# A change to a kernel

A Trainium2 kernel in raw Bass for eight cores. Each change is traced through the code before it is run; then its result is given, and at the end why.

## The reference

~~~python
import jax, jax.numpy as jnp
from jax import lax
import numpy as np
D_MODEL = 1024
BATCH = 32
SEQ = 2048
DEPTH = 2
N_Q_HEADS = 8
N_KV_HEADS = 2
HEAD_DIM = 64
WINDOW = 128
ATTN_BLOCK = 128
ATTN_WIDTH = N_Q_HEADS * HEAD_DIM
KV_WIDTH = N_KV_HEADS * HEAD_DIM
CONV_WIDTH = D_MODEL - ATTN_WIDTH
CONV_KERNEL = 31
IN0_WIDTH = ATTN_WIDTH + 2 * KV_WIDTH + 2 * CONV_WIDTH
POOL_WINDOWS = (2, 4, 8, 16)
POOL_WIDTH = D_MODEL // 2
POOL_GROUP = POOL_WIDTH // len(POOL_WINDOWS)
SGU_WIDTH = D_MODEL - POOL_WIDTH
SGU_HEADS = 4
SGU_HEAD_DIM = SGU_WIDTH // SGU_HEADS
SGU_CHUNK = 128
IN1_WIDTH = POOL_WIDTH + 2 * SGU_WIDTH
D_FF = -(-(8 * D_MODEL) // (3 * 256)) * 256
N_EVEN = (DEPTH + 1) // 2
N_ODD = DEPTH // 2
EPS = 1e-5
kernel_name = "hybrid_swa_conformer_pool_sgu"
def rms_norm(x, g):
    xf = x.astype(jnp.float32)
    y = xf * lax.rsqrt(jnp.mean(xf * xf, axis=-1, keepdims=True) + EPS)
    return (y * g.astype(jnp.float32)).astype(x.dtype)
def layer_norm(x, g, b):
    xf = x.astype(jnp.float32)
    mu = jnp.mean(xf, axis=-1, keepdims=True)
    var = jnp.mean(jnp.square(xf - mu), axis=-1, keepdims=True)
    y = (xf - mu) * lax.rsqrt(var + EPS)
    return (y * g.astype(jnp.float32) + b.astype(jnp.float32)).astype(x.dtype)
def sliding_window_attention(q, k, v, sinks):
    B, S = q.shape[0], q.shape[1]
    nb = S // ATTN_BLOCK
    G = N_Q_HEADS // N_KV_HEADS
    qb = q.reshape(B, nb, ATTN_BLOCK, N_KV_HEADS, G, HEAD_DIM)
    kb = k.reshape(B, nb, ATTN_BLOCK, N_KV_HEADS, HEAD_DIM)
    vb = v.reshape(B, nb, ATTN_BLOCK, N_KV_HEADS, HEAD_DIM)
    def with_prev(t):
        prev = jnp.pad(t, ((0, 0), (1, 0), (0, 0), (0, 0), (0, 0)))[:, :-1]
        return jnp.concatenate([prev, t], axis=2)
    kw, vw = with_prev(kb), with_prev(vb)
    logits = jnp.einsum('bnqkgd,bnskd->bnkgqs', qb, kw).astype(jnp.float32) * (HEAD_DIM ** -0.5)
    qi = jnp.arange(ATTN_BLOCK)[:, None]
    r = jnp.arange(2 * ATTN_BLOCK)[None, :]
    dist = qi + ATTN_BLOCK - r
    band = (dist >= 0) & (dist < WINDOW)
    key_pos = jnp.arange(nb)[:, None, None] * ATTN_BLOCK + r[None] - ATTN_BLOCK
    mask = band[None] & (key_pos >= 0)
    logits = jnp.where(mask[None, :, None, None], logits, -jnp.inf)
    sink = sinks.astype(jnp.float32).reshape(1, 1, N_KV_HEADS, G, 1, 1)
    m = jnp.maximum(jnp.max(logits, axis=-1, keepdims=True), sink)
    p = jnp.exp(logits - m)
    probs = p / (jnp.sum(p, axis=-1, keepdims=True) + jnp.exp(sink - m))
    out = jnp.einsum('bnkgqs,bnskd->bnqkgd', probs.astype(v.dtype), vw)
    return out.reshape(B, S, ATTN_WIDTH)
def conformer_conv(c, conv_w, conv_b, ln_g, ln_b):
    a, gate = jnp.split(c, 2, axis=-1)
    h = a * jax.nn.sigmoid(gate)
    h = lax.conv_general_dilated(
        h, conv_w[:, None, :].astype(h.dtype), window_strides=(1,),
        padding=[(CONV_KERNEL - 1, 0)],
        dimension_numbers=('NWC', 'WIO', 'NWC'),
        feature_group_count=CONV_WIDTH) + conv_b
    h = layer_norm(h, ln_g, ln_b)
    return jax.nn.silu(h)
def multiscale_pool(z, w_pool, scale):
    S = z.shape[1]
    zf = z.astype(jnp.float32)
    cs = jnp.cumsum(zf, axis=1)
    t = jnp.arange(S)
    outs = []
    for g, w in enumerate(POOL_WINDOWS):
        lo, hi = g * POOL_GROUP, (g + 1) * POOL_GROUP
        c = cs[..., lo:hi]
        prev = jnp.pad(c, ((0, 0), (w, 0), (0, 0)))[:, :S]
        cnt = jnp.minimum(t + 1, w).astype(jnp.float32)[:, None]
        pooled = (c - prev) / cnt - zf[..., lo:hi]
        outs.append(jnp.einsum('bsc,cd->bsd', pooled.astype(z.dtype), w_pool[g]))
    return jnp.concatenate(outs, axis=-1) * scale
def chunked_spatial_gating(z, ln_g, ln_b, w_s, b_s):
    B, S = z.shape[0], z.shape[1]
    u, v = jnp.split(jax.nn.gelu(z), 2, axis=-1)
    v = layer_norm(v, ln_g, ln_b)
    nc = S // SGU_CHUNK
    vc = v.reshape(B, nc, SGU_CHUNK, SGU_HEADS, SGU_HEAD_DIM)
    causal = jnp.tril(jnp.ones((SGU_CHUNK, SGU_CHUNK), dtype=bool))
    w = jnp.where(causal[None], w_s, jnp.zeros_like(w_s))
    mixed = jnp.einsum('gts,bcsgh->bctgh', w, vc) + b_s.T[None, None, :, :, None]
    return u * mixed.reshape(B, S, SGU_WIDTH)
def swiglu(h, w_gate, w_up, w_down):
    return (jax.nn.silu(h @ w_gate) * (h @ w_up)) @ w_down
def setup_inputs(seed: int = 0) -> dict:
    key = jax.random.key(seed)
    ks = jax.random.split(key, 24)
    f32 = jnp.float32
    def nrm(k, shape, s):
        return jax.random.normal(k, shape, f32) * s
    def gain(k, shape):
        return 1.0 + 0.02 * jax.random.normal(k, shape, f32)
    return {
        'x': jax.random.normal(ks[0], (BATCH, SEQ, D_MODEL), f32),
        'mix_norm': gain(ks[1], (DEPTH, D_MODEL)),
        'a_w_in': nrm(ks[2], (N_EVEN, D_MODEL, IN0_WIDTH), D_MODEL ** -0.5),
        'a_b_in': nrm(ks[3], (N_EVEN, IN0_WIDTH), 0.02),
        'a_sinks': nrm(ks[4], (N_EVEN, N_Q_HEADS), 1.0),
        'a_conv_w': nrm(ks[5], (N_EVEN, CONV_KERNEL, CONV_WIDTH), CONV_KERNEL ** -0.5),
        'a_conv_b': nrm(ks[6], (N_EVEN, CONV_WIDTH), 0.02),
        'a_cln_g': gain(ks[7], (N_EVEN, CONV_WIDTH)),
        'a_cln_b': nrm(ks[8], (N_EVEN, CONV_WIDTH), 0.02),
        'a_w_out': nrm(ks[9], (N_EVEN, D_MODEL, D_MODEL), D_MODEL ** -0.5),
        'c_w_in': nrm(ks[10], (N_ODD, D_MODEL, IN1_WIDTH), D_MODEL ** -0.5),
        'c_w_pool': nrm(ks[11], (N_ODD, len(POOL_WINDOWS), POOL_GROUP, POOL_GROUP), POOL_GROUP ** -0.5),
        'c_pool_scale': gain(ks[12], (N_ODD, POOL_WIDTH)),
        'c_sln_g': gain(ks[13], (N_ODD, SGU_WIDTH)),
        'c_sln_b': nrm(ks[14], (N_ODD, SGU_WIDTH), 0.02),
        'c_w_s': nrm(ks[15], (N_ODD, SGU_HEADS, SGU_CHUNK, SGU_CHUNK), SGU_CHUNK ** -0.5),
        'c_b_s': gain(ks[16], (N_ODD, SGU_HEADS, SGU_CHUNK)),
        'c_w_out': nrm(ks[17], (N_ODD, D_MODEL, D_MODEL), D_MODEL ** -0.5),
        'ffn_norm': gain(ks[18], (DEPTH, D_MODEL)),
        'ffn_w_gate': nrm(ks[19], (DEPTH, D_MODEL, D_FF), D_MODEL ** -0.5),
        'ffn_w_up': nrm(ks[20], (DEPTH, D_MODEL, D_FF), D_MODEL ** -0.5),
        'ffn_w_down': nrm(ks[21], (DEPTH, D_FF, D_MODEL), D_FF ** -0.5),
        'final_norm': gain(ks[22], (D_MODEL,)),
    }
def reference(x, mix_norm, a_w_in, a_b_in, a_sinks, a_conv_w, a_conv_b, a_cln_g, a_cln_b, a_w_out,
              c_w_in, c_w_pool, c_pool_scale, c_sln_g, c_sln_b, c_w_s, c_b_s, c_w_out,
              ffn_norm, ffn_w_gate, ffn_w_up, ffn_w_down, final_norm):
    B, S = x.shape[0], x.shape[1]
    h = x
    for i in range(DEPTH):
        j = i // 2
        hn = rms_norm(h, mix_norm[i])
        if i % 2 == 0:
            z = hn @ a_w_in[j] + a_b_in[j]
            q = z[..., :ATTN_WIDTH].reshape(B, S, N_Q_HEADS, HEAD_DIM)
            k = z[..., ATTN_WIDTH:ATTN_WIDTH + KV_WIDTH].reshape(B, S, N_KV_HEADS, HEAD_DIM)
            v = z[..., ATTN_WIDTH + KV_WIDTH:ATTN_WIDTH + 2 * KV_WIDTH].reshape(B, S, N_KV_HEADS, HEAD_DIM)
            c = z[..., ATTN_WIDTH + 2 * KV_WIDTH:]
            attn = sliding_window_attention(q, k, v, a_sinks[j])
            conv = conformer_conv(c, a_conv_w[j], a_conv_b[j], a_cln_g[j], a_cln_b[j])
            h = h + jnp.concatenate([attn, conv], axis=-1) @ a_w_out[j]
        else:
            z = hn @ c_w_in[j]
            pool = multiscale_pool(z[..., :POOL_WIDTH], c_w_pool[j], c_pool_scale[j])
            sgu = chunked_spatial_gating(z[..., POOL_WIDTH:], c_sln_g[j], c_sln_b[j], c_w_s[j], c_b_s[j])
            h = h + jnp.concatenate([pool, sgu], axis=-1) @ c_w_out[j]
        h = h + swiglu(rms_norm(h, ffn_norm[i]), ffn_w_gate[i], ffn_w_up[i], ffn_w_down[i])
    return rms_norm(h, final_norm)
~~~

## The kernel

This version passes the check below. Parts that the changes do not touch are left out, as marked.

~~~python
import numpy as np
import concourse.bass as bass
import concourse.mybir as mybir
from concourse.bass_utils import run_bass_kernel_spmd
F32 = mybir.dt.float32
BF = mybir.dt.bfloat16
AF = mybir.ActivationFunctionType
ALU = mybir.AluOpType
AX = mybir.AxisListType
NCORES = 8
D = 1024
KD = 8
NF = 22
ST = 512
NB = 4
EPS = 1e-5
SLAB = 4096
RF = 5
RM = 2
NDIAG = 32
LOOK = 6
PE_MARGIN = 0.8
NDSEM = 8
C_GMIX0, C_GMIX1, C_GFFN0, C_GFFN1 = 0, 8, 16, 24
C_BIN = 32
C_CONVW = 46
C_CONVB = 170
C_CLNG = 174
C_CLNB = 178
C_PSCALE = 182
C_SINK = 186
C_SLNG = 194
NCOL = 198
K_IDENT = 0
K_MASK = 128
K_TRIL = 640
K_POOL = 768
NCST = 768 + 1536
B_SLNB, B_BV, B_GFIN = 0, 512, 640
NBC = 1664
def _esize(dt):
    return 2 if dt == BF else 4
class Op:
    __slots__ = ("id", "stream", "emit", "deps", "sig", "cnt", "dma", "dsem", "dval", "tag", "cost", "lat", "succ",
                 "nrem", "ready", "fin", "table", "prio")
class Prog:
    STREAMS = ("pe", "act", "dve", "pool", "sp")
    def __init__(self):
        self.nc = bass.Bass("TRN2", target_bir_lowering=False)
        self.ops = []
        self.streams = {s: [] for s in self.STREAMS}
        self.track = {}
        self.ndma = {s: 0 for s in self.STREAMS}
        self.dma_ops = {s: [] for s in self.STREAMS}
        self.out_dmas = []
        self.tag = "M"
        self.ranks = (0.0, 0.0)
        self.frozen = set()
        self.pebuf = []
    @staticmethod
    def _rng(ap):
        t = ap.tensor
        es = _esize(ap.dtype)
        dims = ap.ap
        space = str(ap.space)
        if "DRAM" in space.upper() or "HBM" in space.upper():
            lo = ap.offset
            ext = 0
            for (stp, cnt) in dims:
                ext += (cnt - 1) * abs(stp)
            return (t.name, lo * es, (lo + ext + 1) * es, 0, 128, 0, 0, 0)
        pstep, pcnt = dims[0]
        p0 = ap.start_partition()
# ... lines 74 to 77 left out
        if "PSUM" in space.upper():
            b0 = (lo * es) // 2048
            b1 = ((lo + ext + 1) * es + 2047) // 2048
            return ("~psum", b0 * 2048, b1 * 2048, 0, 128, 0, 0, 0)
        S = a = L = 0
        free = [(abs(stp), cnt) for (stp, cnt) in dims[1:] if cnt > 1 and stp != 0]
        if len(free) > 1:
            big = max(stp for stp, cnt in free)
            inner = sum((cnt - 1) * stp for stp, cnt in free if stp < big) + 1
            if inner < big and (lo % big) + inner <= big:
                S, a, L = big * es, (lo % big) * es, inner * es
        return (t.name, lo * es, (lo + ext + 1) * es, p0, p0 + pcnt, S, a, L)
    @staticmethod
    def _hit(r, lo, hi, p0, p1, S, a, L):
        if not (r[0] < hi and lo < r[1] and r[2] < p1 and p0 < r[3]):
            return False
        rS, ra, rL = r[7]
        if S and rS:
# ... lines 96 to 98 left out
        if S or rS:
            if S:
                s_, x0, xl, c0, c1 = S, a, L, r[0], r[1]
            else:
                s_, x0, xl, c0, c1 = rS, ra, rL, lo, hi
            m = c0 % s_
            n = c1 - c0
            if m + n <= s_:
                return x0 < m + n and m < x0 + xl
        return True
    @staticmethod
    def _covers(lo, hi, p0, p1, S, a, L, r):
        if not (lo <= r[0] and r[1] <= hi and p0 <= r[2] and r[3] <= p1):
            return False
        if not S:
            return True
        rS, ra, rL = r[7]
        if rS == S:
            return a <= ra and ra + rL <= a + L
        m = r[0] % S
        return a <= m and m + (r[1] - r[0]) <= a + L
    def pe(self, item, reads, write, cost):
        self.pebuf.append((item, reads, write, cost))
# ... lines 122 to 134 left out
        def emit(e, buf=buf):
            first = None
            ins = None
            for it, rd, w, c in buf:
                ins = it(e)
            return ins
        self.add("pe", emit, rr=reads, ww=writes, cost=sum(c for _, _, _, c in buf))
    def add(self, stream, emit, reads=(), writes=(), dma=False, is_out=False, cost=0.1, lat=0.0, table=None, rr=None,
            ww=None):
        if stream != "pe":
            self.flush()
        op = Op()
        op.id = len(self.ops)
        op.stream = stream
        op.emit = emit
        op.deps = set()
        op.sig = False
        op.cnt = 0
        op.dma = dma
        op.dsem = None
        op.dval = 0
        op.tag = self.tag
        op.prio = self.ranks[0] if stream == "pe" else self.ranks[1]
        op.cost = cost
        op.lat = lat
        op.table = table
        if dma:
            n = self.ndma[stream]
            self.ndma[stream] = n + 1
            op.dsem = n % NDSEM
            op.dval = 16 * (n // NDSEM + 1)
            if n >= NDSEM:
                op.deps.add(self.dma_ops[stream][n - NDSEM].id)
            self.dma_ops[stream].append(op)
            if is_out:
                self.out_dmas.append(op)
        if rr is None:
            rr = [self._rng(a) for a in reads if a is not None]
            ww = [self._rng(a) for a in writes if a is not None]
        for (name, lo, hi, p0, p1, S, a, L) in rr:
            excl = name == "~psum"
            for rec in self.track.get(name, ()):
                if (rec[5] or (excl and rec[6][0] != stream)) and self._hit(rec, lo, hi, p0, p1, S, a, L):
                    op.deps.add(rec[4])
        for (name, lo, hi, p0, p1, S, a, L) in ww:
            assert name not in self.frozen or stream == "pool", name
            for rec in self.track.get(name, ()):
                if self._hit(rec, lo, hi, p0, p1, S, a, L):
                    op.deps.add(rec[4])
        op.deps.discard(op.id)
        ekey = (stream, dma and op.id)
        for (name, lo, hi, p0, p1, S, a, L) in ww:
            lst = self.track.setdefault(name, [])
            lst[:] = [r for r in lst if not self._covers(lo, hi, p0, p1, S, a, L, r)]
            lst.append((lo, hi, p0, p1, op.id, True, ekey, (S, a, L)))
        for (name, lo, hi, p0, p1, S, a, L) in rr:
            if name in self.frozen:
                continue
            lst = self.track.setdefault(name, [])
            lst.append((lo, hi, p0, p1, op.id, False, ekey, (S, a, L)))
        self.ops.append(op)
        return op
    SEM = 0.12
    def schedule(self):
        ops = self.ops
        for op in ops:
            op.succ = []
            op.nrem = len(op.deps)
            op.ready = 0.0
            op.fin = None
        for op in ops:
            for d in op.deps:
                ops[d].succ.append(op)
        free = {s: 0.0 for s in self.STREAMS}
        cand = {s: [] for s in self.STREAMS}
        order = {s: [] for s in self.STREAMS}
        table = [None]
        dfree = [0.0]
        for op in ops:
            if op.nrem == 0:
                cand[op.stream].append(op)
        left = len(ops)
        while left:
            best = None
            bt = 0.0
            for s in self.STREAMS:
                c = cand[s]
                if not c:
                    continue
                t = min(o.ready for o in c)
                if t < free[s]:
                    t = free[s]
                if best is None or t < bt:
                    best, bt = s, t
            c = cand[best]
            pick = None
            for o in c:
                if o.ready <= bt and (pick is None or (o.prio, o.id) < (pick.prio, pick.id)):
                    pick = o
            c.remove(pick)
            dur = pick.cost
            if pick.table is not None and pick.table != "any":
                if table[0] is None or table[0] not in pick.table:
                    dur += 1.28
                    table[0] = pick.table[0]
                elif len(pick.table) == 1:
                    table[0] = pick.table[0]
            if pick.dma:
                st = max(dfree[0], bt)
                dfree[0] = st + dur
                pick.fin = st + dur + pick.lat
                free[best] = bt + 0.1
            else:
                free[best] = bt + dur
                pick.fin = bt + dur + pick.lat
            order[best].append(pick)
            left -= 1
            for o in pick.succ:
                if o.stream == best and not pick.dma:
                    r = pick.fin if best != "pe" else bt + dur
                else:
                    r = pick.fin + self.SEM + (PE_MARGIN if o.stream == "pe" else 0.0)
                if r > o.ready:
                    o.ready = r
                o.nrem -= 1
                if o.nrem == 0:
                    cand[o.stream].append(o)
        self.streams = order
        return max(free.values())
    def emit_all(self, block, sems, dsems):
        self.flush()
        self.model_end = self.schedule()
        ops = self.ops
        for op in ops:
            for d in op.deps:
                dop = ops[d]
                if not dop.dma:
                    if dop.stream == "pe" and op.stream == "pe" and not op.dma:
                        continue
                    dop.sig = True
        for s in self.STREAMS:
            c = 0
            for op in self.streams[s]:
                if (not op.dma) and op.sig:
                    c += 1
                    op.cnt = c
        nwaits = {s: 0 for s in self.STREAMS}
        def run_stream(s, eng):
            seen = {}
            for op in self.streams[s]:
                waits = {}
                for d in op.deps:
                    dop = ops[d]
                    if dop.dma:
                        key = ("d", dop.stream, dop.dsem)
                        val = dop.dval
                    else:
                        if dop.stream == "pe" and s == "pe" and not op.dma:
                            continue
                        key = ("c", dop.stream)
                        val = dop.cnt
                    if waits.get(key, 0) < val:
                        waits[key] = val
                for key, val in waits.items():
                    if seen.get(key, 0) >= val:
                        continue
                    seen[key] = val
                    sem = dsems[key[1]][key[2]] if key[0] == "d" else sems[key[1]]
                    eng.wait_ge(sem, val)
                    nwaits[s] += 1
                ins = op.emit(eng)
                if op.dma:
                    ins.then_inc(dsems[s][op.dsem], 16)
                elif op.sig:
                    ins.then_inc(sems[s], 1)
            if s == "sp":
                fin = {}
                for op in self.out_dmas:
                    key = (op.stream, op.dsem)
                    fin[key] = max(fin.get(key, 0), op.dval)
                for (st_, di), val in fin.items():
                    eng.wait_ge(dsems[st_][di], val)
        @block.tensor
        def _(e):
            run_stream("pe", e)
        @block.scalar
        def _(e):
            run_stream("act", e)
        @block.vector
        def _(e):
            run_stream("dve", e)
        @block.gpsimd
        def _(e):
            run_stream("pool", e)
        @block.sync
        def _(e):
            run_stream("sp", e)
        self.nwaits = nwaits
def perm_q():
    idx = np.zeros(512, dtype=np.int64)
    for c in range(4):
        for half in range(2):
            for d in range(64):
                idx[c * 128 + half * 64 + d] = (half * 4 + c) * 64 + d
    return idx
def perm_in0():
    pq = perm_q()
    cols = list(pq) + list(range(512, 768))
    for cc in range(4):
        cols += list(range(768 + cc * 128, 768 + (cc + 1) * 128))
        cols += list(range(1280 + cc * 128, 1280 + (cc + 1) * 128))
    return np.array(cols, dtype=np.int64)
def host_consts():
# ... lines 348 to 353 left out
    NEG = -30000.0
# ... lines 355 to 362 left out
        prev = np.where((t + 128 - s) < w, 1.0 / w, 0.0)
# ... lines 364 to 369 left out
def slab_list():
    out = [("in0", j) for j in range(4)] + [("out0", j) for j in range(2)]
    out += [("gu0", j) for j in range(11)] + [("dn0", j) for j in range(6)]
    out += [("in1", j) for j in range(3)] + [("out1", j) for j in range(2)]
    out += [("gu1", j) for j in range(11)] + [("dn1", j) for j in range(6)]
    return out
DNF = ((0, 8), (8, 16), (16, 22))
def slab_width(key):
    nm, j = key
    if nm == "in0" and j == 3:
        return 8 * 256
    if nm.startswith("dn"):
        lo, hi = DNF[j % 3]
        return (hi - lo) * 512
    return SLAB
def pack_slabs(a_w_in, a_w_out, c_w_in, c_w_out, wg, wu, wd):
    keys = slab_list()
    wsrc = np.zeros((len(keys), 128, SLAB), dtype=np.float32)
    rows = lambda w: w.reshape(-1, 128, w.shape[1]).transpose(1, 0, 2)
    for i, (nm, j) in enumerate(keys):
# ... lines 390 to 402 left out
        else:
            l = int(nm[2])
            half, part = divmod(j, 3)
            lo, hi = DNF[part]
            blk = rows(wd[l][lo * 128:hi * 128, half * 512:(half + 1) * 512])
        n = slab_width((nm, j))
        wsrc[i, :, :n] = blk.reshape(128, n)
# ... lines 410 to 452 left out
def build(nseq, seqlen, dbg=None):
    pg = Prog()
    nc = pg.nc
    nst_seq = seqlen // ST
    ntiles = nseq * nst_seq
    keys = slab_list()
    kidx = {k: i for i, k in enumerate(keys)}
    dram_in = lambda name, shape: nc.dram_tensor(name, shape, F32, kind="ExternalInput").ap()
    x = dram_in("x", [nseq, seqlen, D])
    wsrc = dram_in("wsrc", [len(keys), 128, SLAB])
    cols_d = dram_in("cols", [128, NCOL])
    rows_d = dram_in("rows", [1, 512])
# ... lines 465 to 468 left out
    out = nc.dram_tensor("out", [nseq, seqlen, D], F32, kind="ExternalOutput").ap()
    wscr = nc.dram_tensor("wscr", [len(keys), 128, SLAB], BF).ap()
    import contextlib
    es = contextlib.ExitStack()
    with es:
        sb = lambda name, shape, dt: es.enter_context(nc.sbuf_tensor(name, shape, dt))
# ... lines 475 to 480 left out
        bvb = sb("bvb", [128, 128], F32)
        gfin = sb("gfin", [128, 1024], F32)
        sgb = sb("sgb", [128, 4, 128], F32)
        poolm = sb("poolm", [128, 12, 128], BF)
        wpool_b = sb("wpool_b", [128, 4, 128], BF)
        wst_b = sb("wst_b", [128, 4, 128], BF)
        col_eps = sb("col_eps", [128, 1], F32)
        col_mh = sb("col_mh", [128, 1], F32)
        stat = sb("stat", [128, 6, 16], F32)
        small = sb("small", [128, 2, 32], F32)
        vsm = sb("vsm", [128, 4, 16], F32)
        diagbuf = sb("diagbuf", [128, NDIAG, 128], BF)
        ringF = sb("ringF", [128, RF, SLAB], BF)
        ringM = sb("ringM", [128, RM, SLAB], BF)
        h = [sb("h%d" % i, [128, NB, D], F32) for i in range(3)]
        hnT_F = sb("hnTF", [128, NB, KD, 128], BF)
        hnT_M = sb("hnTM", [128, NB, KD, 128], BF)
        hnrow = [sb("hnr%d" % i, [128, D], BF) for i in range(2)]
        sqj = sb("sqj", [128, 512], BF)
        actb = sb("actb", [128, NF, ST], BF)
        th = [sb("th%d" % i, [128, ST], F32) for i in range(2)]
        kT = sb("kT", [128, 128 + ST], BF)
        vtok = sb("vtok", [128, 1 + NB, 128], BF)
        glu = sb("glu", [128, 4, 30 + ST], BF)
        zprev = sb("zprev", [128, 512], BF)
        catA = sb("catA", [128, NB, 4, 128], BF)
        catB = sb("catB", [128, 4, ST], BF)
        arena = sb("arena", [128, 8 * 1024], BF)
        psum = es.enter_context(nc.psum_tensor("psum", [128, 8, 512], F32))
        sems = {s: es.enter_context(nc.semaphore("sem_" + s)) for s in Prog.STREAMS}
        dsems = {s: [es.enter_context(nc.semaphore("dsem_%s%d" % (s, i))) for i in range(NDSEM)]
                 for s in ("sp", "pool", "act")}
        block = es.enter_context(nc.Block())
        KB = 1024
        def view(t, off_b, nelem, dt):
            o = off_b // 2
            n = nelem * _esize(dt) // 2
            v = t[:, o:o + n]
            return v if dt == BF else v.bitcast(dt)
        hm_flat = hnT_M[:].rearrange("p b k t -> p (b k t)")
        ab_flat = actb[:].rearrange("p f t -> p (f t)")
        Sm = view(arena, 0, 1024, F32).rearrange("p (g s) -> p g s", s=256)
        gl_th = view(arena, 0, 512, F32)
        gl_a = view(arena, 2 * KB, 512, F32)
        Pn = view(arena, 4 * KB, 1024, BF).rearrange("p (g s) -> p g s", s=256)
        PT = view(arena, 6 * KB, 1024, BF).rearrange("p (a c) -> p a c", c=512)
        cv = view(arena, 8 * KB, 2048, F32).rearrange("p (c t) -> p c t", t=ST)
        cvb = view(hm_flat, 0, 2048, BF).rearrange("p (c t) -> p c t", t=ST)
        cvq = view(hm_flat, 4 * KB, 2048, BF).rearrange("p (c t) -> p c t", t=ST)
        rst = view(hm_flat, 0, 512, F32)
        ztok = view(arena, 0, 2048, BF).rearrange("p (b c) -> p b c", c=512)
        vg = [view(arena, 4 * KB + i * 2 * KB, 512, F32) for i in range(2)]
        vln = view(arena, 8 * KB, 2048, BF).rearrange("p (b c) -> p b c", c=512)
        sgt = [view(arena, 12 * KB + i * 2 * KB, 512, F32) for i in range(2)]
        uT = catB
        cstg = view(ab_flat, 0, 1536, F32)
        wsf = view(ab_flat, 8 * KB, 512, F32).rearrange("p (g t) -> p g t", t=128)
        wpf = view(ab_flat, 10 * KB, 512, F32).rearrange("p (g t) -> p g t", t=128)
        slnb = view(ab_flat, 12 * KB, 512, F32)
        rowf = view(ab_flat, 14 * KB, 512, F32)[0:1, :]
        onef = view(ab_flat, 16 * KB, 128, F32)[0:1, :]
        trilf = view(ab_flat, 17 * KB, 128, F32)
        FROZEN = ("cols_s", "nsink", "hbg", "identb", "mask2", "onesm_b", "bvb", "gfin", "sgb", "poolm", "wpool_b",
                  "wst_b", "col_eps", "col_mh", "wscr")
        def fsz(ap):
            n = 1
            for stp, c in ap.ap[1:]:
                n *= c
            return n
        def insb(ap):
            return "PSUM" not in str(ap.space).upper()
        def mm(o, lhsT, rhs, start, stop):
            n = fsz(o)
            c = max(n, 64) / 2400.0 + 0.003
            if lhsT.dtype == F32:
                c *= 4
            pg.pe(lambda e: e.matmul(o, lhsT=lhsT, rhs=rhs, start=start, stop=stop), [lhsT, rhs], o, c)
        def tr(o, in_, idn):
            pg.pe(lambda e: e.transpose(o, in_, idn), [in_, idn], o, 0.057)
        TABS = {"Tanh": ("exp", "silu", "gelu"), "Exp": ("exp",), "Silu": ("silu",), "Gelu_apprx_tanh": ("gelu",),
                "Sqrt": ("sqrt",)}
        def act(o, in_, func, bias=None, scale=None, accum=None):
            kw = {}
            rd = [in_]
            if bias is not None:
                kw["bias"] = bias
                if not isinstance(bias, float):
                    rd.append(bias)
            if scale is not None:
                kw["scale"] = scale
                if not isinstance(scale, float):
                    rd.append(scale)
            wr = [o]
            c = 0.17 + fsz(o) * 0.00083
            if accum is not None:
                kw["accum_out"] = accum
                wr.append(accum)
                c += 0.1
            tab = TABS.get(str(func).split(".")[-1], "any")
            pg.add("act", lambda e: e.activation(out=o, in_=in_, func=func, **kw), reads=rd, writes=wr, cost=c,
                   table=tab)
        def vcost(o, ins, fast):
            n = fsz(o)
            k = 0.00104
            if fast and insb(o) and all(insb(a) for a in ins):
                k *= 0.5
            return 0.15 + n * k
        def tt(o, a, b, op, eng="dve"):
            c = vcost(o, [a, b], o.dtype == BF and a.dtype == BF and b.dtype == BF)
            if eng == "pool":
                c = 0.15 + fsz(o) * 0.0022
            pg.add(eng, lambda e: e.tensor_tensor(out=o, in0=a, in1=b, op=op), reads=[a, b], writes=[o], cost=c)
        def ts(o, a, s1, op0, s2=None, op1=None, eng="dve"):
# ... lines 594 to 598 left out
            c = vcost(o, [a], True)
            if eng == "pool":
                c = 0.08 + fsz(o) * 0.0023
            if op1 is None:
# ... lines 603 to 607 left out
        def stt(o, a, s, b, op0, op1):
            rd = [a, b]
            if not isinstance(s, float):
                rd.append(s)
            pg.add("dve", lambda e: e.scalar_tensor_tensor(out=o, in0=a, scalar=s, in1=b, op0=op0, op1=op1),
                   reads=rd, writes=[o], cost=vcost(o, [a, b], False))
        def cp(o, a, eng="dve"):
            if eng == "act":
                pg.add("act", lambda e: e.activation(out=o, in_=a, func=AF.Copy), reads=[a], writes=[o],
                       cost=0.17 + fsz(o) * 0.00083, table="any")
            else:
                c = vcost(o, [a], True) if eng == "dve" else 0.15 + fsz(o) * 0.0015
                pg.add(eng, lambda e: e.tensor_copy(out=o, in_=a), reads=[a], writes=[o], cost=c)
        def memset(o, val, eng="dve"):
            pg.add(eng, lambda e: e.memset(o, val), reads=[], writes=[o], cost=0.1 + fsz(o) * 0.0005)
        def recip(o, a):
            pg.add("dve", lambda e: e.reciprocal(out=o, in_=a), reads=[a], writes=[o], cost=0.15 + fsz(o) * 0.0064)
        def reduce_max(o, a):
            pg.add("dve", lambda e: e.tensor_reduce(out=o, in_=a, axis=AX.X, op=ALU.max), reads=[a], writes=[o],
                   cost=0.15 + fsz(a) * 0.00104)
        def dma(o, in_, q="sp", rd_track=True, is_out=False, kind="ld"):
            reads = [in_] if rd_track else []
            n = 4 if o.dtype == F32 else 2
            for stp, c in o.ap:
                n *= c
            rate = 0.114e6 if kind == "cast" else 0.29e6
            pg.add(q, lambda e: e.dma_start(out=o, in_=in_), reads=reads, writes=[o], dma=True, is_out=is_out,
                   cost=n / rate, lat=2.5)
        def col(c):
            return cols[:, c:c + 1]
        bank = lambda b: psum[:, b, :]
        bankb = lambda b: psum[:, b, :].bitcast(BF)
        BF_ = (0, 1, 2)
        BM_ = (3, 4, 5, 6, 7)
        rr = {"f": 0, "m": 0}
        def fbank():
            rr["f"] += 1
            return BF_[rr["f"] % len(BF_)]
        def mbank():
            rr["m"] += 1
            return BM_[rr["m"] % len(BM_)]
        conv_state = {"n": 0}
        def conv_to(n):
            while conv_state["n"] < min(n, len(keys)):
                i = conv_state["n"]
                conv_state["n"] = i + 1
                w = slab_width(keys[i])
                dma(wscr[i, :, 0:w], wsrc[i, :, 0:w], q="pool", rd_track=False, kind="cast")
        class Ring:
            def __init__(self, buf, slots):
                self.buf = buf
                self.slots = slots
                self.seq = []
                self.loaded = 0
                self.used = 0
                self.freed = 0
            def fill(self):
                while self.loaded < min(self.freed + self.slots, len(self.seq)):
                    q = self.loaded
                    self.loaded = q + 1
                    key = self.seq[q]
                    i = kidx[key]
                    conv_to(i + 1 + LOOK)
                    w = slab_width(key)
                    dma(self.buf[:, q % self.slots, 0:w], wscr[i, :, 0:w], q="sp")
            def take(self, key):
                q = self.used
                assert self.seq[q] == key, (self.seq[q], key)
                assert q < self.loaded
                self.used = q + 1
                return self.buf[:, q % self.slots, :]
            def free(self):
                self.freed += 1
                self.fill()
        rF = Ring(ringF, RF)
        rM = Ring(ringM, RM)
        dma(cols[:], cols_d, rd_track=False)
        dma(cstg[:, 0:768], cst_d[:, 0:768], rd_track=False)
        for t_ in range(min(3, ntiles)):
            s_, st_ = divmod(t_, nst_seq)
            if t_ == 0:
                dma(h[0][:], x[s_, st_ * ST:(st_ + 1) * ST, :].rearrange("(b p) d -> p b d", p=128), rd_track=False)
        dma(wsf, wst_d, rd_track=False)
        dma(wpf, wpool_d, rd_track=False)
        dma(slnb, bc_d[:, B_SLNB:B_SLNB + 512], rd_track=False)
        dma(bvb[:], bc_d[:, B_BV:B_BV + 128], rd_track=False)
        dma(gfin[:], bc_d[:, B_GFIN:B_GFIN + 1024], rd_track=False)
        dma(rowf, rows_d, rd_track=False)
        conv_to(LOOK)
        cp(identb[:], cstg[:, K_IDENT:K_IDENT + 128])
        cp(mask2[:], cstg[:, K_MASK:K_MASK + 512].rearrange("p (a s) -> p a s", s=256))
        cp(trilf, cstg[:, K_TRIL:K_TRIL + 128])
        dma(cstg[:], cst_d[:, K_POOL:K_POOL + 1536], rd_track=False)
        memset(onesm_b[:], 1.0 / 512.0)
        memset(onef, 1.0)
        memset(col_eps[:], EPS)
        memset(col_mh[:], -0.5)
        memset(kT[:, 0:128], 0.0)
        memset(vtok[:, 0, :], 0.0)
        memset(zprev[:], 0.0)
        ts(nsink[:], cols[:, C_SINK:C_SINK + 8], -1.0, ALU.mult)
        for cc in range(4):
            ts(hbg[:, cc:cc + 1], col(C_BIN + 7 + 2 * cc), 0.5, ALU.mult)
        for g in range(4):
            tt(wsf[:, g, :], wsf[:, g, :], trilf, ALU.mult)
        cp(wst_b[:], wsf)
        cp(wpool_b[:], wpf)
        cp(poolm[:], cstg[:].rearrange("p (m t) -> p m t", t=128))
        bk0 = mbank()
        for g in range(4):
            o_ = psum[:, bk0, g * 128:(g + 1) * 128]
            mm(o_, slnb[:, g * 128:(g + 1) * 128], wsf[:, g, :], True, False)
            mm(o_, onef, rowf[:, g * 128:(g + 1) * 128], False, True)
        cp(sgb[:], bank(bk0).rearrange("p (g t) -> p g t", t=128))
        pg.flush()
        pg.frozen = set(FROZEN)
        def load_x(ti):
            if ti >= ntiles:
                return
            s_, st_ = divmod(ti, nst_seq)
            dma(h[ti % 3][:], x[s_, st_ * ST:(st_ + 1) * ST, :].rearrange("(b p) d -> p b d", p=128), rd_track=False)
        S_A, S_F0, S_C, S_F1, S_FIN, S_C2 = range(6)
        def ss(stg, half, b):
            return stat[:, stg, half * 4 + b:half * 4 + b + 1]
        def rstd(stg, b):
            return stat[:, stg, 8 + b:9 + b]
        def pow_rstd(stg, b):
            pg.add("pool", lambda e, o=rstd(stg, b): e.tensor_tensor(out=o, in0=o, in1=col_mh[:], op=ALU.pow),
                   reads=[rstd(stg, b), col_mh[:]], writes=[rstd(stg, b)], cost=0.5)
        def resid(hh, b, half, src_bank, stg, half_scale):
            hs = hh[:, b, half * 512:(half + 1) * 512]
            if half_scale:
                stt(hs, bank(src_bank), 0.5, hs, ALU.mult, ALU.add)
            else:
                tt(hs, bank(src_bank), hs, ALU.add)
            act(sqj[:], hs, AF.Square, scale=1.0 / 32.0, accum=ss(stg, half, b))
            if half == 1:
                stt(rstd(stg, b), ss(stg, 1, b), EPS, ss(stg, 0, b), ALU.add, ALU.add)
                pow_rstd(stg, b)
        def n_scale(hh, stg, b):
            act(hnrow[b % 2][:], hh[:, b, :], AF.Copy, scale=rstd(stg, b))
        def n_tr(stg, b, gcol, dst):
            bk = mbank()
            pv = bankb(bk).rearrange("p (k t) -> p k t", t=128)
            for k in range(KD):
                tr(pv[:, k, :], hnrow[b % 2][:, k * 128:(k + 1) * 128], identb[:])
            g_ = cols[:, gcol:gcol + 8].unsqueeze(2).broadcast_to([128, 8, 128])
            tt(dst[:, b, :, :], pv, g_, ALU.mult)
        MM = 216
        def norm_items(hh, stg, gcol, dst):
            it = []
            it.append((lambda: (n_scale(hh, stg, 0), n_scale(hh, stg, 1)), 0, 2500))
            it.append((lambda: n_tr(stg, 0, gcol, dst), 2 * MM, 500))
            it.append((lambda: (n_scale(hh, stg, 2), n_tr(stg, 1, gcol, dst)), 2 * MM, 500))
            it.append((lambda: (n_scale(hh, stg, 3), n_tr(stg, 2, gcol, dst)), 2 * MM, 2000))
            it.append((lambda: n_tr(stg, 3, gcol, dst), 2 * MM, 2500))
            return it
        def out_items(hh, lhs, nm, stg, gcol, dst):
            it = []
            box = {}
            def grp(half, b):
                if b == 0:
                    box["w"] = rM.take((nm, half)).rearrange("p (k c) -> p k c", c=512)
                w = box["w"]
                bk = mbank()
                for k in range(KD):
                    mm(bank(bk), lhs(k, b), w[:, k, :], k == 0, k == KD - 1)
                resid(hh, b, half, bk, stg, False)
                if b == NB - 1:
                    rM.free()
            for half in range(2):
                for b in range(NB):
                    it.append((lambda half=half, b=b: grp(half, b), 8 * MM, 1500))
                    if half == 1 and b == 2:
                        it.append((lambda: n_scale(hh, stg, 0), 0, 0))
                    if half == 1 and b == 3:
                        it.append((lambda: n_scale(hh, stg, 1), 0, 500))
                        it.append((lambda: n_tr(stg, 0, gcol, dst), 2 * MM, 500))
            it.append((lambda: (n_scale(hh, stg, 2), n_tr(stg, 1, gcol, dst)), 2 * MM, 1500))
            it.append((lambda: (n_scale(hh, stg, 3), n_tr(stg, 2, gcol, dst)), 2 * MM, 2500))
            it.append((lambda: n_tr(stg, 3, gcol, dst), 2 * MM, 1500))
            return it
        dstate = {"i": 0}
        def gen_diag(cc):
            slots = []
            for j in range(31):
                dslot = dstate["i"] % NDIAG
                dstate["i"] += 1
                ts(diagbuf[:, dslot, :], identb[:], col(C_CONVW + cc * 31 + j), ALU.mult, 0.5, ALU.mult, eng="pool")
                slots.append(dslot)
            return slots
        def A_items(ti):
            s_, st_ = divmod(ti, nst_seq)
            first = st_ == 0
            hh = h[ti % 3]
            hT = hnT_M
            it = []
            def stats(b):
                act(hnrow[b % 2][:], hh[:, b, :], AF.Square, scale=1.0 / 32.0, accum=ss(S_A, 0, b))
                ts(rstd(S_A, b), ss(S_A, 0, b), EPS, ALU.add)
                pow_rstd(S_A, b)
            def start():
                if first:
                    memset(glu[:, :, 0:30], 0.0)
                else:
                    cp(kT[:, 0:128], kT[:, ST:ST + 128], eng="pool")
                    cp(vtok[:, 0, :], vtok[:, NB, :], eng="pool")
                    cp(glu[:, :, 0:30], glu[:, :, ST:ST + 30], eng="pool")
                for b in range(NB):
                    stats(b)
            it.append((start, 0, 4000))
            it += norm_items(hh, S_A, C_GMIX0, hT)
            box = {}
            def take(j):
                wid = 512 if j < 3 else 256
                box["w"] = rM.take(("in0", j))[:, 0:8 * wid].rearrange("p (k c) -> p k c", c=wid)
            def chan(bk, c0):
                w = box["w"]
                for k in range(KD):
                    mm(bank(bk).rearrange("p (b t) -> p b t", t=128), w[:, k, c0:c0 + 128], hT[:, :, k, :],
                       k == 0, k == KD - 1)
            def q_(c):
                if c == 0:
                    take(0)
                bk = mbank()
                chan(bk, c * 128)
                act(catA[:, :, c, :], bank(bk).rearrange("p (b t) -> p b t", t=128), AF.Identity, bias=col(C_BIN + c))
                if c == 3:
                    rM.free()
                    take(1)
            def k_():
                bk = mbank()
                chan(bk, 0)
                act(kT[:, 128:128 + ST], bank(bk), AF.Identity, bias=col(C_BIN + 4))
            def v_():
                bk = mbank()
                w = box["w"]
                for b in range(NB):
                    for k in range(KD):
                        mm(psum[:, bk, b * 128:(b + 1) * 128], hT[:, b, k, :], w[:, k, 128:256], k == 0, k == KD - 1)
                tt(vtok[:, 1:1 + NB, :], bank(bk).rearrange("p (b c) -> p b c", c=128),
                   bvb[:].unsqueeze(1).broadcast_to([128, NB, 128]), ALU.add)
            def ga(cc):
                bk = mbank()
                chan(bk, {0: 256, 1: 0, 2: 256, 3: 0}[cc])
                act(gl_a, bank(bk), AF.Identity, bias=col(C_BIN + 6 + 2 * cc))
            def gg(cc):
                bk = mbank()
                chan(bk, {0: 384, 1: 128, 2: 384, 3: 128}[cc])
                act(gl_th, bank(bk), AF.Tanh, bias=hbg[:, cc:cc + 1], scale=0.5)
                stt(glu[:, cc, 30:30 + ST], gl_th, 1.0, gl_a, ALU.add, ALU.mult)
                if cc in (0, 2):
                    rM.free()
                    take(2 if cc == 0 else 3)
                if cc == 3:
                    rM.free()
# ... lines 864 to 871 left out
            B_T, B_O, B_CV = 5, 6, 7
            dsl = {}
            def conv(cc, part):
                if part == 0:
                    dsl[cc] = gen_diag(cc)
                for j in (range(0, 16) if part == 0 else range(16, 31)):
                    mm(bank(B_CV), diagbuf[:, dsl[cc][j], :], glu[:, cc, j:j + ST], j == 0, j == 30)
                if part == 1:
                    act(cv[:, cc, :], bank(B_CV), AF.Identity, bias=col(C_CONVB + cc))
                    act(cvb[:, cc, :], bank(B_CV), AF.Identity, bias=col(C_CONVB + cc))
                    act(cvq[:, cc, :], bank(B_CV), AF.Square, bias=col(C_CONVB + cc))
            def ln1():
                for cc in range(4):
                    mm(bank(B_CV), onesm_b[:], cvb[:, cc, :], cc == 0, cc == 3)
                for cc in range(4):
                    mm(bank(B_T), onesm_b[:], cvq[:, cc, :], cc == 0, cc == 3)
                act(rst, bank(B_CV), AF.Square)
                tt(rst, bank(B_T), rst, ALU.subtract)
                act(rst, rst, AF.Sqrt, bias=col_eps[:], scale=1.0)
                recip(rst, rst)
            def ln2(cc):
                tt(cv[:, cc, :], cv[:, cc, :], bank(B_CV), ALU.subtract)
                stt(cv[:, cc, :], cv[:, cc, :], col(C_CLNG + cc), rst, ALU.mult, ALU.mult)
                act(catB[:, cc, :], cv[:, cc, :], AF.Silu, bias=col(C_CLNB + cc))
# ... lines 896 to 907 left out
            def att_E(p):
                so = small[:, p % 2, :]
                for g in range(4):
                    act(Sm[:, g, :], Sm[:, g, :], AF.Exp, bias=so[:, 4 + g:5 + g], scale=0.125,
                        accum=so[:, 16 + g:17 + g])
                act(so[:, 12:16], so[:, 8:12], AF.Exp)
                tt(so[:, 16:20], so[:, 16:20], so[:, 12:16], ALU.add)
                recip(so[:, 20:24], so[:, 16:20])
                for g in range(4):
                    ts(Pn[:, g, :], Sm[:, g, :], so[:, 20 + g:21 + g], ALU.mult)
            def att_T(p):
                PTp = bankb(B_T).rearrange("p (a g q) -> p a g q", g=4, q=128)
                for a in range(2):
                    for g in range(4):
                        tr(PTp[:, a, g, :], Pn[:, g, a * 128:(a + 1) * 128], identb[:])
                cp(PT[:], bankb(B_T).rearrange("p (a c) -> p a c", c=512), eng="act")
            def att_PV(p):
                b, kv = divmod(p, 2)
                ph = kv * 64
                for a in range(2):
                    mm(psum[ph:ph + 64, B_O, :], vtok[:, b + a, ph:ph + 64], PT[:, a, :], a == 0, a == 1)
                if kv == 1:
                    cp(catA[:, b, :, :], bank(B_O).rearrange("p (g q) -> p g q", q=128), eng="act")
# ... lines 931 to 936 left out
            NP = 2 * NB
# ... lines 938 to 952 left out
            return it
        def C_items(ti):
            s_, st_ = divmod(ti, nst_seq)
            first = st_ == 0
# ... lines 957 to 960 left out
            def take(j):
                box["w"] = rM.take(("in1", j)).rearrange("p (k c) -> p k c", c=512)
            def tok(bk, b):
                for k in range(KD):
                    mm(bank(bk), hT[:, b, k, :], box["w"][:, k, :], k == 0, k == KD - 1)
            def z_(b):
                if b == 0:
                    take(0)
                bk = mbank()
                tok(bk, b)
                cp(ztok[:, b, :], bank(bk), eng=("act" if b % 2 else "dve"))
                if b == NB - 1:
                    rM.free()
                    take(1)
# ... lines 975 to 990 left out
            def vn_(b):
                ts(vln[:, b, :], vg[b % 2], vsm[:, b, 6:7], ALU.subtract, vsm[:, b, 8:9], ALU.mult)
            def u_(c):
                bk = mbank()
                for k in range(KD):
                    mm(bank(bk).rearrange("p (b t) -> p b t", t=128), box["w"][:, k, c * 128:(c + 1) * 128],
                       hT[:, :, k, :], k == 0, k == KD - 1)
                act(uT[:, c, :], bank(bk), AF.Gelu_apprx_tanh)
                if c == 3:
                    rM.free()
# ... lines 1001 to 1014 left out
            def pw_(g):
                bk = mbank()
                v4 = bank(bk).rearrange("p (b t) -> p b t", t=128)
                mm(v4, wpool_b[:, g, :], catA[:, :, g, :], True, True)
                act(catA[:, :, g, :], v4, AF.Copy, scale=col(C_PSCALE + g))
            def sg_(g):
                bk = mbank()
                for b in range(NB):
                    mm(psum[:, bk, b * 128:(b + 1) * 128], vln[:, b, g * 128:(g + 1) * 128], wst_b[:, g, :], True, True)
                t4 = sgt[g % 2].rearrange("p (b t) -> p b t", t=128)
                stt(t4, bank(bk).rearrange("p (b t) -> p b t", t=128), col(C_SLNG + g),
                    sgb[:, g:g + 1, :].broadcast_to([128, NB, 128]), ALU.mult, ALU.add)
                tt(catB[:, g, :], sgt[g % 2], uT[:, g, :], ALU.mult)
# ... lines 1028 to 1045 left out
            return it
        def F_items(ti, l):
            hh = h[ti % 3]
            hT = hnT_F
# ... lines 1050 to 1052 left out
            def g_(f):
                if f % 2 == 0:
                    box["w"] = rF.take(("gu%d" % l, f // 2)).rearrange("p (k c) -> p k c", c=512)
                bk = fbank()
                box["bg"] = bk
                c0 = (f % 2) * 128
                for k in range(KD):
                    mm(bank(bk).rearrange("p (b t) -> p b t", t=128), box["w"][:, k, c0:c0 + 128], hT[:, :, k, :],
                       k == 0, k == KD - 1)
                act(th[f % 2][:], bank(bk), AF.Tanh, scale=0.5)
            def u_(f):
# ... lines 1064 to 1071 left out
                tt(actb[:, f, :], bank(bk), th[f % 2][:], ALU.mult)
            def d_(half, b, part):
                if b == 0 and part == 0:
                    box["d"] = [rF.take(("dn%d" % l, half * 3 + j)).rearrange("p (f c) -> p f c", c=512) for j in range(3)]
# ... lines 1076 to 1092 left out
            return it
        def fin_items(ti):
            hh = h[ti % 3]
            s_, st_ = divmod(ti, nst_seq)
            def fin(b):
                stt(hh[:, b, :], hh[:, b, :], rstd(S_FIN, b), gfin[:], ALU.mult, ALU.mult)
                t0 = st_ * ST + b * 128
                dma(out[s_, t0:t0 + 128, :], hh[:, b, :], q="sp", is_out=True)
            return [(lambda b=b: fin(b)) for b in range(NB)]
        for t_ in range(1, ntiles):
# ... lines 1103 to 1107 left out
        for t_ in range(1, ntiles):
# ... lines 1109 to 1121 left out
        def run(items, tag, ranks):
            pg.tag = tag
            pg.ranks = ranks
            for itm in items:
                fn = itm[0] if isinstance(itm, tuple) else itm
                fn()
                pg.flush()
# ... lines 1129 to 1143 left out
_CACHE = {}
def kernel(**inputs):
    xs = np.asarray(inputs["x"])
    B, S, _ = xs.shape
# ... lines 1148 to 1157 left out
~~~

## The check

Each version is built for the chip and then run in the instruction-level simulator with its race detector on. The run must end, and the outputs must be finite and agree with the reference within bounds. A version can fail by a data race, a semaphore race, a deadlock, NaN or inf, wrong values, a read of memory that it has not written, or a refusal by the build. The simulator fills memory that was never written with NaN and refuses most reads of bytes that still belong to an earlier tile. The race detector takes semaphore waits and drains, with what follows from them, as order. Queue order serves between TensorE's matmuls and transposes, except in the row-tile case below; on another engine it does not order a compute instruction's write after an earlier compute instruction's read, whatever the distance. It also counts as data races, when nothing orders them, two engines on one PSUM bank and 32-partition quadrant, reads included; two matmuls from different row tiles of one tiling mode into one bank and quadrant; and two Pool instructions in which different Q7 cores both read or both write the same 16 partitions, the cores being counted from each operand's start partition. A wait on an engine's compute instruction covers its earlier compute instructions. Most reads of SBUF or PSUM bytes last written under another tensor's name are refused, padding included.

## Change 1, to the kernel above

~~~diff
--- before.py
+++ after.py
@@ -17,10 +17,10 @@
 SLAB = 4096
 RF = 5
 RM = 2
-NDIAG = 32
-LOOK = 6
+NDIAG = 28
+LOOK = 0
 PE_MARGIN = 0.8
-NDSEM = 8
+NDS = {"sp": 12, "act": 4, "pool": 8}
 C_GMIX0, C_GMIX1, C_GFFN0, C_GFFN1 = 0, 8, 16, 24
 C_BIN = 32
 C_CONVW = 46
@@ -159,13 +159,6 @@
         op.lat = lat
         op.table = table
         if dma:
-            n = self.ndma[stream]
-            self.ndma[stream] = n + 1
-            op.dsem = n % NDSEM
-            op.dval = 16 * (n // NDSEM + 1)
-            if n >= NDSEM:
-                op.deps.add(self.dma_ops[stream][n - NDSEM].id)
-            self.dma_ops[stream].append(op)
             if is_out:
                 self.out_dmas.append(op)
         if rr is None:
@@ -209,7 +202,7 @@
         cand = {s: [] for s in self.STREAMS}
         order = {s: [] for s in self.STREAMS}
         table = [None]
-        dfree = [0.0]
+        dfree = {s: 0.0 for s in self.STREAMS}
         for op in ops:
             if op.nrem == 0:
                 cand[op.stream].append(op)
@@ -240,8 +233,16 @@
                 elif len(pick.table) == 1:
                     table[0] = pick.table[0]
             if pick.dma:
-                st = max(dfree[0], bt)
-                dfree[0] = st + dur
+                prev = self.dma_ops[best]
+                n = len(prev)
+                pick.dsem = n % NDS[best]
+                pick.dval = 16 * (n // NDS[best] + 1)
+                if n >= NDS[best]:
+                    pick.deps.add(prev[n - NDS[best]].id)
+                    bt = max(bt, prev[n - NDS[best]].fin)
+                prev.append(pick)
+                st = max(dfree[best], bt)
+                dfree[best] = st + dur
                 pick.fin = st + dur + pick.lat
                 free[best] = bt + 0.1
             else:
@@ -496,7 +497,7 @@
         hnT_F = sb("hnTF", [128, NB, KD, 128], BF)
         hnT_M = sb("hnTM", [128, NB, KD, 128], BF)
         hnrow = [sb("hnr%d" % i, [128, D], BF) for i in range(2)]
-        sqj = sb("sqj", [128, 512], BF)
+        sqj = {c: sb("sqj" + c, [128, 512], BF) for c in "FM"}
         actb = sb("actb", [128, NF, ST], BF)
         th = [sb("th%d" % i, [128, ST], F32) for i in range(2)]
         kT = sb("kT", [128, 128 + ST], BF)
@@ -508,7 +509,7 @@
         arena = sb("arena", [128, 8 * 1024], BF)
         psum = es.enter_context(nc.psum_tensor("psum", [128, 8, 512], F32))
         sems = {s: es.enter_context(nc.semaphore("sem_" + s)) for s in Prog.STREAMS}
-        dsems = {s: [es.enter_context(nc.semaphore("dsem_%s%d" % (s, i))) for i in range(NDSEM)]
+        dsems = {s: [es.enter_context(nc.semaphore("dsem_%s%d" % (s, i))) for i in range(NDS[s])]
                  for s in ("sp", "pool", "act")}
         block = es.enter_context(nc.Block())
         KB = 1024
@@ -630,7 +631,7 @@
             n = 4 if o.dtype == F32 else 2
             for stp, c in o.ap:
                 n *= c
-            rate = 0.114e6 if kind == "cast" else 0.29e6
+            rate = 0.085e6 if kind == "cast" else 0.29e6
             pg.add(q, lambda e: e.dma_start(out=o, in_=in_), reads=reads, writes=[o], dma=True, is_out=is_out,
                    cost=n / rate, lat=2.5)
         def col(c):
@@ -683,17 +684,15 @@
         rM = Ring(ringM, RM)
         dma(cols[:], cols_d, rd_track=False)
         dma(cstg[:, 0:768], cst_d[:, 0:768], rd_track=False)
-        for t_ in range(min(3, ntiles)):
-            s_, st_ = divmod(t_, nst_seq)
-            if t_ == 0:
-                dma(h[0][:], x[s_, st_ * ST:(st_ + 1) * ST, :].rearrange("(b p) d -> p b d", p=128), rd_track=False)
+        for b_ in range(NB):
+            dma(h[0][:, b_, :], x[0, b_ * 128:(b_ + 1) * 128, :], rd_track=False)
         dma(wsf, wst_d, rd_track=False)
         dma(wpf, wpool_d, rd_track=False)
         dma(slnb, bc_d[:, B_SLNB:B_SLNB + 512], rd_track=False)
         dma(bvb[:], bc_d[:, B_BV:B_BV + 128], rd_track=False)
         dma(gfin[:], bc_d[:, B_GFIN:B_GFIN + 1024], rd_track=False)
         dma(rowf, rows_d, rd_track=False)
-        conv_to(LOOK)
+        conv_to(len(keys))
         cp(identb[:], cstg[:, K_IDENT:K_IDENT + 128])
         cp(mask2[:], cstg[:, K_MASK:K_MASK + 512].rearrange("p (a s) -> p a s", s=256))
         cp(trilf, cstg[:, K_TRIL:K_TRIL + 128])
@@ -725,7 +724,9 @@
             if ti >= ntiles:
                 return
             s_, st_ = divmod(ti, nst_seq)
-            dma(h[ti % 3][:], x[s_, st_ * ST:(st_ + 1) * ST, :].rearrange("(b p) d -> p b d", p=128), rd_track=False)
+            for b in range(NB):
+                t0 = st_ * ST + b * 128
+                dma(h[ti % 3][:, b, :], x[s_, t0:t0 + 128, :], rd_track=False)
         S_A, S_F0, S_C, S_F1, S_FIN, S_C2 = range(6)
         def ss(stg, half, b):
             return stat[:, stg, half * 4 + b:half * 4 + b + 1]
@@ -740,7 +741,7 @@
                 stt(hs, bank(src_bank), 0.5, hs, ALU.mult, ALU.add)
             else:
                 tt(hs, bank(src_bank), hs, ALU.add)
-            act(sqj[:], hs, AF.Square, scale=1.0 / 32.0, accum=ss(stg, half, b))
+            act(sqj["F" if half_scale else "M"][:], hs, AF.Square, scale=1.0 / 32.0, accum=ss(stg, half, b))
             if half == 1:
                 stt(rstd(stg, b), ss(stg, 1, b), EPS, ss(stg, 0, b), ALU.add, ALU.add)
                 pow_rstd(stg, b)
~~~

### Trace

1. The diff, in order.
 - `NDIAG` goes 32 to 28, which sets the slot count of `diagbuf` and the modulus in `gen_diag`.
 - `LOOK` goes 6 to 0, the lead of the casts into `wscr`.
 - `NDSEM = 8` becomes `NDS`, with sp 12, act 4 and pool 8.
 - `add` no longer assigns `dsem`/`dval`. `schedule` does so at pick time, adding the slot-reuse dependency, and `dfree` becomes one value per stream.
 - `sqj` becomes two tensors, `sqjF` and `sqjM`, selected in `resid`.
 - `dsems` is sized by `NDS[s]`.
 - The modelled cast rate changes, which affects cost only.
 - The first `h[0]` load and `load_x` are split into four 128-row DMAs.
 - `conv_to(len(keys))` issues every cast at setup.

2. `NDIAG`: does a diagonal slot live long enough? `gen_diag` runs `for j in range(31)` with `dslot = dstate["i"] % NDIAG`. It writes `diagbuf[:, dslot, :]` on Pool and returns all 31 slots. For cc = 0, i starts at 0. j = 0 gets slot 0, j = 1 slot 1, j = 2 slot 2, j = 27 slot 27. Then j = 28 gets 28 % 28 = 0, j = 29 slot 1 and j = 30 slot 2. The returned list names slots 0, 1 and 2 twice.

3. When are they read? `conv(cc, 0)` first runs `dsl[cc] = gen_diag(cc)` to the end. Only then does it add the matmuls for j in 0..15, each with `diagbuf[:, dsl[cc][j], :]`. So in the order in which `add` sees the operations, the Pool write for j = 28 into slot 0 precedes the matmul for j = 0. The tracker makes write 28 depend on write 0, because `_hit` on the same bytes gives a write-after-write edge. Write 28's range covers write 0's, so `_covers` drops the older record. The matmul for j = 0 then depends on write 28. Any schedule that respects these edges gives matmul 0 the diagonal of tap 28. Matmuls 1 and 2 likewise get taps 29 and 30.

4. The later channels: for cc = 1, i starts at 31, so j = 0 has slot 31 % 28 = 3. j = 28 has i = 59, and 59 % 28 = 3, so the collision repeats. For cc = 2, i = 62 gives slot 6, and i = 90 gives slot 6. For cc = 3, i = 93 gives slot 9, and i = 121 gives slot 9. Three of 31 taps are wrong in every channel of every tile. With 32 slots the 31 live slots were distinct, which is what the old constant provided.

5. Is this a race rather than wrong numbers? The Pool rewrite is ordered after the first Pool write by a semaphore wait, because `run_stream` skips same-stream waits only for PE. The matmul waits on Pool's count for the later write. For the next cc, a write to a slot depends on the earlier matmuls that read it. Every access is ordered, and all bytes are written under the name `diagbuf`, so neither a race nor an unwritten read follows.

6. Size of the error: taps 0..2 multiply `glu[:, cc, j:j + ST]` by the weights of taps 28..30. The weights are independent normals of equal spread, so the convolution error is about sqrt(2·3/31), near 0.44 of its own spread. It passes through the layer norm and silu into half of the concatenated input of `a_w_out`. It stays finite and is far above bf16 rounding.

7. Does the SBUF sum grow? `diagbuf` loses 4·128·2 = 1024 bytes per partition and the second `sqj` adds 512·2 = 1024. The net change is zero.

8. `sqj`: `resid` is the only printed user and indexes the dict by "F" or "M". The outputs are write-only scratch, and `add` tracks each by its own name. Parts of `C_items` and `F_items` are left out, so a further user cannot be checked.

9. Semaphore slots: can two DMAs in flight share one semaphore? `schedule` takes n as `len(prev)`, in the emitted order. For sp, n = 0 gets slot 0 with value 16, n = 11 slot 11 with 16, and n = 12 slot 0 with 32 plus `pick.deps.add(prev[0].id)`. `run_stream` turns that into `wait_ge(dsem_sp0, 16)` before DMA 12 issues. The Trainium skill's DMA page says that only the full increment means landed and asks for one semaphore per in-flight slot; this wait gives that. For pool, DMA 8 waits for DMA 0, and the last cast, n = 44, has slot 4 and value 96 after a wait for 80.

10. Is the late dependency safe for order? It is added after `nrem` was counted, so it is never decremented. It points to an operation already placed earlier on the same stream, so no cycle forms. `emit_all` builds its waits after `schedule`, so values exist before use, and the final wait over `out_dmas` reads the same fields. There are 24 DMA semaphores as before.

11. Casts: there are 45 keys (4+2+11+6+3+2+11+6). All casts are added before `pg.frozen` is set, so the `wscr` write records exist when `fill` reads slab i. `conv_to(i + 1 + LOOK)` then does nothing. Each ring load still depends on its cast through `track["wscr"]`.

12. Split x loads: tile 0 reads rows b·128 to b·128+127 of `x[0]` into `h[0][:, b, :]`, the same bytes as the rearranged load. `load_x` does the same with `t0 = st_ * ST + b * 128`. Each is tracked by its own range against the earlier users of that `h`.

13. Forecast: the build and the run should complete, since synchronization is regenerated from tracked dependencies and space is level. The certain fault is the 31-diagonal set in 28 slots, which puts taps 28..30 in place of taps 0..2 on every schedule. The remaining doubt is a left-out user of `sqj`, or of the old `NDSEM` name, which would stop the build first. The version is expected to end with finite outputs that disagree with the reference.

Verdict before the run: it gives wrong values (chance of passing: 3 in 100).

### Result

The version gave wrong values.

~~~text
output 0 (32, 2048, 1024): relative error 2.148e-01 (under 2e-2 is asked for); farthest at (16, 1385, 338): 1.4974431991577148 for 0.1205851286649704
~~~

## Trying a fix

Steps 2 to 4 found this fault. The relative error 2.148e-01 of output 0, finite and far above 2e-2, fits the three replaced taps sized in step 6. Element (16, 1385, 338), 1.497 for 0.121, is only the farthest; no race or unwritten read is reported.

~~~diff
--- before.py
+++ after.py
@@ -790,7 +790,7 @@
             return it
         dstate = {"i": 0}
-        def gen_diag(cc):
+        def gen_diag(cc, taps):
             slots = []
-            for j in range(31):
+            for j in taps:
                 dslot = dstate["i"] % NDIAG
                 dstate["i"] += 1
@@ -874,7 +874,9 @@
             dsl = {}
             def conv(cc, part):
+                taps = range(0, 16) if part == 0 else range(16, 31)
                 if part == 0:
-                    dsl[cc] = gen_diag(cc)
-                for j in (range(0, 16) if part == 0 else range(16, 31)):
+                    dsl[cc] = []
+                dsl[cc] += gen_diag(cc, taps)
+                for j in taps:
                     mm(bank(B_CV), diagbuf[:, dsl[cc][j], :], glu[:, cc, j:j + ST], j == 0, j == 30)
                 if part == 1:
~~~

Each half writes 16 or 15 diagonals, distinct among 28 slots. Writes 28 to 30 are now added after the part-0 matmuls that read their slots, so the tracker makes Pool wait for PE; no wait points forward. Space and NDIAG stay as changed. The accumulation in B_CV keeps its order. The remaining risks are a likely absent second caller of gen_diag in a left-out line, and a smaller fault hidden by this error. Chance of passing: 90 in 100.

The patched version passed the check.

The run confirms that generating each half's diagonals just before its matmuls cures the fault with `NDIAG = 28`; the patched version was not run on a chip. In return, the Pool writes for taps 28 to 30 wait for the first half's matmuls. Raising `NDIAG` to at least 31 should also serve, for 768 bytes more per partition (not run). The absence of a second caller of `gen_diag` was a guess at left-out lines.

## Why change 1 failed

The rule comes from the code: a slot of a rotating buffer may be written again only after the last read of its entry has been added, and the tracker orders an overwrite without keeping the older value. Here 31 entries are written before the first is read, so at least 31 slots are needed. Before the change, `NDIAG = 32` covered them. A chip would be harmed too: the Pool writes and matmuls follow the same semaphore order, so the weights would be wrong there as well (not run).

The trace in hindsight. The forecast and its cause were right. Steps 2 and 3 decided it, and the patched version bears them out, since it passes with the slot count left as the change set it. Recounted, these hold: the repeats on slots 3, 6 and 9, about 0.44 in step 6, 45 keys with the last cast on slot 4 at value 96, 24 semaphores, and 1024 bytes leaving and arriving. Step 8 rested on left-out lines for further users of `sqj`, and step 13 kept the old `NDSEM` name as a doubt; the run reached an output comparison, so neither stopped the build. No second fault showed.

To carry over. When a change shrinks a rotating buffer, count the most entries that are written and still to be read at any point in the order in which the code adds its operations; a dependency tracker orders an overwrite without noticing that the older value was still needed.
